# Expert phase: one weight-sum set traded for one more slot in the expert weight ring

A Trainium2 kernel in raw Bass, reviewed for correctness before it was run.

## The reference

~~~python
import math
import jax, jax.numpy as jnp
from jax import lax
import numpy as np
D_MODEL = 1024
BATCH = 1
SEQ = 256
DEPTH = 2
D_RNN = D_MODEL
N_LRU_BLOCKS = 8
LRU_BLOCK = D_RNN // N_LRU_BLOCKS
CONV_WIDTH = 4
CONV_PAD_LEFT = 1
LRU_C = 8.0
HEAD_DIM = 64
HEADS_PER_GROUP = 4
WINDOWS = (128, 512, 2048)
DILATIONS = (1, 4, 16)
N_GROUPS = len(WINDOWS)
N_ATT_HEADS = N_GROUPS * HEADS_PER_GROUP
ATT_WIDTH = N_ATT_HEADS * HEAD_DIM
ATT_OUT = HEADS_PER_GROUP * HEAD_DIM
ROT_DIM = HEAD_DIM // 4
ROPE_THETA = 500000.0
BAND_BLOCK = 64
N_BRANCHES = 2
IN_WIDTH = 2 * D_RNN + 3 * ATT_WIDTH + N_BRANCHES * D_MODEL
D_FF = 2816
N_EXPERTS = 8
TOP_K = 2
D_EXPERT = 3584
N_DENSE = (DEPTH + 1) // 2
N_MOE = DEPTH // 2
RMS_EPS = 1e-6
kernel_name = "hybrid_rglru_dilated_attn_moe_encoder"
def rms_norm(x, g):
    xf = x.astype(jnp.float32)
    y = xf * lax.rsqrt(jnp.mean(xf * xf, axis=-1, keepdims=True) + RMS_EPS)
    return (y * g.astype(jnp.float32)).astype(x.dtype)
def rotary_tables(seq_len):
    pos = jnp.arange(seq_len, dtype=jnp.float32)
    inv_freq = ROPE_THETA ** (-jnp.arange(0, ROT_DIM, 2, dtype=jnp.float32) / ROT_DIM)
    ang = pos[:, None] * inv_freq[None, :]
    return jnp.cos(ang), jnp.sin(ang)
def partial_rotary(t, cos, sin):
    half = ROT_DIM // 2
    rot = t[..., :ROT_DIM].astype(jnp.float32)
    t1, t2 = rot[..., :half], rot[..., half:]
    c, s = cos[None, :, None, :], sin[None, :, None, :]
    rotated = jnp.concatenate([t1 * c - t2 * s, t2 * c + t1 * s], axis=-1).astype(t.dtype)
    return jnp.concatenate([rotated, t[..., ROT_DIM:]], axis=-1)
def centred_depthwise_conv(x, w, b):
    S = x.shape[1]
    xp = jnp.pad(x, ((0, 0), (CONV_PAD_LEFT, CONV_WIDTH - 1 - CONV_PAD_LEFT), (0, 0)))
    y = b
    for j in range(CONV_WIDTH):
        y = y + xp[:, j:j + S] * w[j]
    return y
def _linear_scan_combine(left, right):
    a_l, b_l = left
    a_r, b_r = right
    return a_l * a_r, a_r * b_l + b_r
def rg_lru_direction(xc, w_r, b_r, w_i, b_i, lam, reverse):
    B, S, _ = xc.shape
    xb = xc.reshape(B, S, N_LRU_BLOCKS, LRU_BLOCK)
    r = jax.nn.sigmoid(jnp.einsum('bsnc,ncd->bsnd', xb, w_r.astype(jnp.float32)).reshape(B, S, D_RNN) + b_r)
    i = jax.nn.sigmoid(jnp.einsum('bsnc,ncd->bsnd', xb, w_i.astype(jnp.float32)).reshape(B, S, D_RNN) + b_i)
    log_a = -LRU_C * r * jax.nn.softplus(-lam.astype(jnp.float32))
    a = jnp.exp(log_a)
    u = jnp.sqrt(-jnp.expm1(2.0 * log_a)) * (i * xc)
    if reverse:
        a, u = jnp.flip(a, axis=1), jnp.flip(u, axis=1)
    _, h = lax.associative_scan(_linear_scan_combine, (a, u), axis=1)
    if reverse:
        h = jnp.flip(h, axis=1)
    return h
def dilated_band_attention(q, k, v, dilation, half_keys):
    B, S, H, Dh = q.shape
    L = S // dilation
    def by_residue(t):
        return t.reshape(B, L, dilation, H, Dh).transpose(0, 2, 1, 3, 4)
    qs, ks, vs = by_residue(q), by_residue(k), by_residue(v)
    C = math.gcd(L, BAND_BLOCK)
    nb = L // C
    W = C + 2 * half_keys
    pad = ((0, 0), (0, 0), (half_keys, half_keys), (0, 0), (0, 0))
    kp, vp = jnp.pad(ks, pad), jnp.pad(vs, pad)
    idx = (jnp.arange(nb) * C)[:, None] + jnp.arange(W)[None, :]
    kb = kp[:, :, idx].astype(jnp.float32)
    vb = vp[:, :, idx].astype(jnp.float32)
    qb = qs.reshape(B, dilation, nb, C, H, Dh).astype(jnp.float32)
    s = jnp.einsum('brnqhd,brnkhd->brnhqk', qb, kb) * (HEAD_DIM ** -0.5)
    rel = jnp.arange(W)[None, :] - half_keys - jnp.arange(C)[:, None]
    band = jnp.abs(rel) <= half_keys
    kpos = idx - half_keys
    in_range = (kpos >= 0) & (kpos < L)
    mask = band[None, :, :] & in_range[:, None, :]
    s = jnp.where(mask[None, None, :, None, :, :], s, -jnp.inf)
    lse = jax.nn.logsumexp(s, axis=-1)
    p = jnp.exp(s - lse[..., None])
    o = jnp.einsum('brnhqk,brnkhd->brnqhd', p, vb)
    o = o.reshape(B, dilation, L, H, Dh).transpose(0, 2, 1, 3, 4).reshape(B, S, H, Dh)
    lse = lse.transpose(0, 1, 2, 4, 3).reshape(B, dilation, L, H).transpose(0, 2, 1, 3).reshape(B, S, H)
    return o, lse
def hybrid_mixer(h, w_in, conv_w, conv_b, w_rgate, b_rgate, w_igate, b_igate, lru_lambda,
                 w_proj_lru, w_proj_att, w_out, cos, sin):
    B, S, _ = h.shape
    z = h @ w_in
    cuts = [int(c) for c in np.cumsum([D_RNN, D_RNN, ATT_WIDTH, ATT_WIDTH, ATT_WIDTH])]
    x_rnn, y_gate, q, k, v, g = jnp.split(z, cuts, axis=-1)
    xc = centred_depthwise_conv(x_rnn, conv_w, conv_b).astype(jnp.float32)
    h_fwd = rg_lru_direction(xc, w_rgate[0], b_rgate[0], w_igate[0], b_igate[0], lru_lambda[0], False)
    h_bwd = rg_lru_direction(xc, w_rgate[1], b_rgate[1], w_igate[1], b_igate[1], lru_lambda[1], True)
    lru = ((h_fwd + h_bwd) * jax.nn.gelu(y_gate.astype(jnp.float32), approximate=True)).astype(h.dtype)
    branch_lru = lru @ w_proj_lru
    q = partial_rotary(q.reshape(B, S, N_ATT_HEADS, HEAD_DIM), cos, sin)
    k = partial_rotary(k.reshape(B, S, N_ATT_HEADS, HEAD_DIM), cos, sin)
    v = v.reshape(B, S, N_ATT_HEADS, HEAD_DIM)
    outs, lses = [], []
    for grp in range(N_GROUPS):
        sl = slice(grp * HEADS_PER_GROUP, (grp + 1) * HEADS_PER_GROUP)
        o, lse = dilated_band_attention(q[:, :, sl], k[:, :, sl], v[:, :, sl],
                                        DILATIONS[grp], WINDOWS[grp] // (2 * DILATIONS[grp]))
        outs.append(o)
        lses.append(lse)
    mix = jax.nn.softmax(jnp.stack(lses, axis=0), axis=0)
    att = jnp.sum(mix[..., None] * jnp.stack(outs, axis=0), axis=0)
    branch_att = att.reshape(B, S, ATT_OUT).astype(h.dtype) @ w_proj_att
    gates = jax.nn.sigmoid(g.astype(jnp.float32)).reshape(B, S, N_BRANCHES, D_MODEL)
    merged = gates[:, :, 0] * branch_lru.astype(jnp.float32) + gates[:, :, 1] * branch_att.astype(jnp.float32)
    return merged.astype(h.dtype) @ w_out
def swiglu(h, w_gate, w_up, w_down):
    return (jax.nn.silu(h @ w_gate) * (h @ w_up)) @ w_down
def moe_swiglu(h, w_router, w_gate, w_up, w_down):
    logits = (h @ w_router).astype(jnp.float32)
    top_val, top_idx = lax.top_k(logits, TOP_K)
    top_w = jax.nn.softmax(top_val, axis=-1)
    combine = jnp.sum(jax.nn.one_hot(top_idx, N_EXPERTS, dtype=jnp.float32) * top_w[..., None], axis=-2)
    out = jnp.zeros(h.shape, jnp.float32)
    for e in range(N_EXPERTS):
        y = swiglu(h, w_gate[e], w_up[e], w_down[e]).astype(jnp.float32)
        out = out + combine[..., e:e + 1] * y
    return out.astype(h.dtype)
def setup_inputs(seed: int = 0) -> dict:
    key = jax.random.key(seed)
    ks = jax.random.split(key, 24)
    f32 = jnp.float32
    def nrm(k, shape, fan_in):
        return jax.random.normal(k, shape, f32) * (fan_in ** -0.5)
    u = jax.random.uniform(ks[10], (DEPTH, 2, D_RNN), f32, 0.9, 0.999)
    a0 = u ** (1.0 / LRU_C)
    lru_lambda = jnp.log(a0) - jnp.log1p(-a0)
    return {
        "x": jax.random.normal(ks[0], (BATCH, SEQ, D_MODEL), f32),
        "norm_mix_g": 1.0 + 0.02 * jax.random.normal(ks[1], (DEPTH, D_MODEL), f32),
        "w_in": nrm(ks[2], (DEPTH, D_MODEL, IN_WIDTH), D_MODEL),
        "conv_w": nrm(ks[3], (DEPTH, CONV_WIDTH, D_RNN), CONV_WIDTH),
        "conv_b": 0.02 * jax.random.normal(ks[4], (DEPTH, D_RNN), f32),
        "w_rgate": nrm(ks[5], (DEPTH, 2, N_LRU_BLOCKS, LRU_BLOCK, LRU_BLOCK), LRU_BLOCK),
        "b_rgate": 0.02 * jax.random.normal(ks[6], (DEPTH, 2, D_RNN), f32),
        "w_igate": nrm(ks[7], (DEPTH, 2, N_LRU_BLOCKS, LRU_BLOCK, LRU_BLOCK), LRU_BLOCK),
        "b_igate": 0.02 * jax.random.normal(ks[8], (DEPTH, 2, D_RNN), f32),
        "lru_lambda": lru_lambda,
        "w_proj_lru": nrm(ks[11], (DEPTH, D_RNN, D_MODEL), D_RNN),
        "w_proj_att": nrm(ks[12], (DEPTH, ATT_OUT, D_MODEL), ATT_OUT),
        "w_out": nrm(ks[13], (DEPTH, D_MODEL, D_MODEL), D_MODEL),
        "norm_ffn_g": 1.0 + 0.02 * jax.random.normal(ks[14], (DEPTH, D_MODEL), f32),
        "w_dense_gate": nrm(ks[15], (N_DENSE, D_MODEL, D_FF), D_MODEL),
        "w_dense_up": nrm(ks[16], (N_DENSE, D_MODEL, D_FF), D_MODEL),
        "w_dense_down": nrm(ks[17], (N_DENSE, D_FF, D_MODEL), D_FF),
        "w_router": nrm(ks[18], (N_MOE, D_MODEL, N_EXPERTS), D_MODEL),
        "w_exp_gate": nrm(ks[19], (N_MOE, N_EXPERTS, D_MODEL, D_EXPERT), D_MODEL),
        "w_exp_up": nrm(ks[20], (N_MOE, N_EXPERTS, D_MODEL, D_EXPERT), D_MODEL),
        "w_exp_down": nrm(ks[21], (N_MOE, N_EXPERTS, D_EXPERT, D_MODEL), D_EXPERT),
        "final_norm_g": 1.0 + 0.02 * jax.random.normal(ks[22], (D_MODEL,), f32),
    }
def reference(x, norm_mix_g, w_in, conv_w, conv_b, w_rgate, b_rgate, w_igate, b_igate, lru_lambda,
              w_proj_lru, w_proj_att, w_out, norm_ffn_g, w_dense_gate, w_dense_up, w_dense_down,
              w_router, w_exp_gate, w_exp_up, w_exp_down, final_norm_g):
    cos, sin = rotary_tables(x.shape[1])
    for layer in range(DEPTH):
        hn = rms_norm(x, norm_mix_g[layer])
        x = x + hybrid_mixer(hn, w_in[layer], conv_w[layer], conv_b[layer], w_rgate[layer], b_rgate[layer],
                             w_igate[layer], b_igate[layer], lru_lambda[layer], w_proj_lru[layer],
                             w_proj_att[layer], w_out[layer], cos, sin)
        hn = rms_norm(x, norm_ffn_g[layer])
        j = layer // 2
        if layer % 2 == 0:
            x = x + swiglu(hn, w_dense_gate[j], w_dense_up[j], w_dense_down[j])
        else:
            x = x + moe_swiglu(hn, w_router[j], w_exp_gate[j], w_exp_up[j], w_exp_down[j])
    return rms_norm(x, final_norm_g)
_drawn_inputs = setup_inputs
def setup_inputs(seed=0):
    import zlib
    import numpy as np
    out = dict(_drawn_inputs(seed))
    spreads = {}
    factors = {'b_rgate': 3.326, 'b_igate': 2.945, 'final_norm_g': 2.824}
    for name, (base, spread) in spreads.items():
        noise = np.random.default_rng([zlib.crc32(name.encode()), seed]).standard_normal(out[name].shape)
        drawn = base * np.exp(spread * noise) if base else spread * noise
        out[name] = __import__('jax').numpy.asarray(drawn.astype(out[name].dtype))
    for name, factor in factors.items():
        out[name] = (out[name] * factor).astype(out[name].dtype)
    return out
~~~

## The kernel before

This version passed the check below.

Parts that the change does not touch are left out, as marked.

~~~python
from collections import deque
from contextlib import ExitStack
import numpy as np
import concourse.bass as bass
from concourse import mybir
F32 = mybir.dt.float32
F32R = mybir.dt.float32r
I32 = mybir.dt.int32
ALU = mybir.AluOpType
ACT = mybir.ActivationFunctionType
AX = mybir.AxisListType
P = 128
D = 1024
KT = D // P
T = 256
TB = T // P
DEPTH = 2
CB = 512
HEADS, SLOTS, GROUPS, DH = 12, 4, 3, 64
QK = 2 * HEADS * DH
VW = HEADS * DH
WINDOWS, DILATIONS = (128, 512, 2048), (1, 4, 16)
UNITS = TB * SLOTS
PAIRS = UNITS // 2
KEYS = T + 2 * P
RES = 4
F_DENSE, F_EXP, EXPERTS = 2816, 3584, 8
EPS = 1e-6
SCALE = DH ** -0.5
NEG = -1e30
PART = 2048
HALF = PART // 2
R = 6
H = 4
LAG = 3
MIXER = ([(("x", n), "n", i) for i in range(2) for n in range(2)]
         + [(("qkv", n), "n", i) for n in range(4) for i in range(2)] + [(("qkv", 4), "h", 0)]
         + [((w, n), "n", i) for w in ("y", "g1", "g0") for n in range(2) for i in range(2)]
         + [(("lru", 0), "n", i) for i in range(2)] + [(("att", 0), "w", 0)]
         + [(("lru", 1), "n", i) for i in range(2)]
         + [(("out", n), "n", i) for n in range(2) for i in range(2)])
DSTEPS = F_DENSE // CB
STRIP = 32
GROUPS_E = 3
CAP = STRIP * GROUPS_E
LANES = P // STRIP
UNITS_E = 2
LANE_W = F_EXP // (UNITS_E * LANES)
UNIT_W = LANES * LANE_W
UNIT_TILES = LANE_W // STRIP
UNIT_PARTS = 2 * KT
def dense_order():
    out = []
    for c in range(DSTEPS + 1):
        kind, parts = ("n", 2) if c < DSTEPS else ("h", 1)
        step = [((w, c), kind, i) for w in ("gate", "up") for i in range(parts)]
        out += sorted(step, key=lambda part: part[2]) if c == 0 else step
        if c:
            out += [(("down", c - 1, n), "n", 0) for n in range(2)]
    return out[:-1] + [(("down", DSTEPS, 0), "s", 0)] + out[-1:]
IN_ORDER = (((1, 0), (1, 1), (0, 0), (0, 1), (1, 2), (0, 2), (0, 3), (1, 3)),
            ((0, 0), (0, 1), (1, 0), (0, 2), (1, 1), (0, 3), (1, 2), (1, 3)))
GATE_PARTS = [2 * (order.index((0, KT // 2 - 1)) + 1) for order in IN_ORDER]
SIDE = LANE_W // 2
PAIRS_E = KT // 2
def expert_order():
    out = [("in", u, 2 * p + k, m) for u in range(UNITS_E) for m, p in IN_ORDER[u] for k in range(2)]
    return out + [("down", d) for d in range(UNITS_E * UNIT_TILES // 2)]
E_ORDER = expert_order()
E_PARTS = len(E_ORDER)
N_IN = E_ORDER.index(("down", 0))
N_DOWN = E_PARTS - N_IN
AT_COMBINE = [2, 2, 4, 4]
WHOLE = N_DOWN // 4 * 4
HID_TURNS = TB * (P // STRIP) ** 2
PUT_OFF = 3
E_TURNS = 4
TURNED_G = GROUPS_E * (P // STRIP)
SLOW = 2
SETS = 4
AHEAD = 4
SLOTS_E = 2 * PAIRS_E + N_DOWN
PAIR_AT = [E_ORDER.index(("in", 0, kt, 0)) for kt in range(0, KT, 2)]
DOWN_AT = [N_IN + d for d in range(N_DOWN)]
assert SLOTS_E % 2 == 0
ROW_ACT = 12
ROW_DVE = 6
BY_GROUP = (2, 0, 1)
def schedule():
    steps = []
    def norm_half(k, n):
        steps.extend([("xg", k, n), ("sq", k, n)])
    norm_half(0, 0)
    steps.append(("tn", 0, 0))
    norm_half(0, 1)
    for L in range(DEPTH):
        side = {}
        def at(gap, *what):
            side.setdefault(gap, []).extend(what)
        if L == 0:
            for i in range(4):
                at(1 + i / 2, ("rate", i))
        at(3, ("evac", ("x", 0)))
        at(4, ("tx", 0), ("evac", ("x", 1)), ("conv", 0))
        at(5, ("tx", 1), ("lg", 0, 0), ("conv", 1))
        at(6, ("evac", ("qkv", 0)), ("conv", 2), ("lg", 0, 1))
        at(7, ("conv", 3), ("lg", 0, 2))
        at(8, ("evac", ("qkv", 1)), ("lg", 0, 3))
        at(10, ("evac", ("qkv", 2)))
        for i, gap in enumerate((11, 11.5, 14)):
            at(gap, ("rope", i))
        at(12, ("evac", ("qkv", 3)), ("lg", 1, 0))
        at(13, ("evac", ("qkv", 4)), ("lg", 1, 1))
        at(14, ("lg", 1, 2))
        at(14.5, ("lg", 1, 3))
        at(15, ("evac", ("y", 0)))
        at(17, ("evac", ("y", 1)))
        for (d, hf), (tanh, decay, root, scan) in zip(
                ((0, 0), (0, 1), (1, 0), (1, 1)),
                ((8, 8.5, 9.5, 10), (10.5, 11, 12, 12.5), (13.5, 14, 15, 15.5), (16.5, 17, 17.5, 18))):
            at(tanh, ("la", d, hf))
            at(decay + (d == 1 and hf == 0) / 2, ("lx", d, hf))
# ... lines 123 to 191 left out
                if ended and name == ("gate", DSTEPS):
                    steps.append(("th", L, DSTEPS - 1))
    return steps + [("rl", 0), ("tn", 2 * DEPTH - 1, 1), ("rl", 1), ("rs", 2 * DEPTH - 1)]
STEPS = schedule()
def tables():
    half_at, last_half, pair, freed, kinds = {}, {}, {}, {}, {}
    uses, ring = [0, 0, 0], {2: 0, 3: 1}
    todo = []
    for L in range(DEPTH):
        todo += [((L, n), k, i, 2) for n, k, i in MIXER]
        if L == 0:
            todo += [((L, n), k, i, 3) for n, k, i in dense_order()]
    for j, (key, kind, i, width) in enumerate(todo):
        half_at[key, i], last_half[key] = 2 * j, 2 * j + 2
        if key not in kinds:
            kinds[key] = kind
            pair[key], freed[key] = [], []
            for _ in range(2 if kind in "ws" else 1):
                if key[1][0] == "lru":
                    p = 2
                else:
                    p = ring[width] % width
                    ring[width] += 1
                pair[key].append(p)
                freed[key].append(uses[p])
                uses[p] += TB
    turn, n = {}, 0
    highs, h = {}, 0
    count = {"tn": 2, "tx": 2, "ty": 2, "tq": 1, "ap": 2, "av": 1, "tm": 2, "th": 2}
    for s in STEPS:
        if s[0] in count:
            turn[s] = n
            n += count[s[0]]
        if s[0] in ("tn", "av", "tm", "th", "tc"):
            h += count.get(s[0], 1)
            highs[s] = h
    return half_at, last_half, pair, freed, kinds, turn, n, 2 * len(todo), highs
HALF_AT, LAST_HALF, PAIR, FREED, KIND, TURN, N_TURN, N_HALF, HIGHS = tables()
STATIC_PARTS = N_HALF // 2
assert E_PARTS % SLOW == 0 and LANE_W % STRIP == 0 and UNIT_W <= PART
WIDE = R + H
RING = WIDE + 1
def wide_ring():
    loads = [(STATIC_PARTS + R - 1 - i) // R for i in range(R)] + [0] * (RING - R)
    place, value = [], []
    for m in range(EXPERTS * E_PARTS):
        p = (STATIC_PARTS + m) % R if m < R else m if m < RING else place[m - RING]
        loads[p] += 1
        place.append(p)
        value.append(16 * loads[p])
    return place, value, loads
PLACE, LANDED_AT, LOADS = wide_ring()
C_ID, C_IOTA, C_BEFORE, C_ONES = 0, P, 2 * P, 3 * P
C_MASK = 4 * P
C_COS = C_MASK + TB * KEYS
C_SIN = C_COS + TB * 8
C_LOW = C_SIN + TB * 8
C_END = C_LOW + EXPERTS * EXPERTS
V_CONVW = 0
V_CONVB = V_CONVW + DEPTH * 4 * KT
V_BR = V_CONVB + DEPTH * KT
V_BI = V_BR + DEPTH * 2 * KT
V_LAM = V_BI + DEPTH * 2 * KT
V_ROUTER = V_LAM + DEPTH * 2 * KT
V_END = V_ROUTER + KT * EXPERTS
def build(nc, stream, e_in, e_down, gates_w, x_in, norms, consts_in, vecs_in, out, tokens, table):
    with ExitStack() as ctx:
        def keep(name, shape, dt=F32, into=ctx):
            return into.enter_context(nc.sbuf_tensor(name, shape, dt))
        def sem(name):
            return ctx.enter_context(nc.semaphore(name))
        keep("front", [P, 480])
        with ExitStack() as m:
            wide = keep("wide", [P, WIDE, PART], into=m)
        raw = keep("raw", [P, R, PART])
        w_hi = keep("w_hi", [P, H, HALF], F32R)
        w_lo = keep("w_lo", [P, H, HALF], F32R)
        x = keep("x", [P, TB, D])
        with ExitStack() as m:
            sums_a = keep("sums_a", [P, SETS // 2, 4, CB], into=m)
        a_hi = keep("a_hi", [P, KT, T], F32R)
        a_lo = keep("a_lo", [P, KT, T], F32R)
        xn = keep("xn", [P, TB, D])
        gain = keep("gain", [P, D])
        const = keep("const", [P, C_END])
        vec = keep("vec", [P, V_END])
        NC = DEPTH * 2 * KT
        rate = keep("rate", [P, 3, NC])
        small = keep("small", [P, 64])
        keep("back", [P, 16])
        with ExitStack() as m:
            wg = keep("wg", [P, 2, 2, KT, P], into=m)
        with ExitStack() as m:
            sm = keep("sm", [P, 2, 2, KEYS], into=m)
            pt = [keep(f"pt{i}", [P, KEYS // P, P], into=m) for i in range(2)]
            att_hi = keep("att_hi", [P, 2, T], F32R, m)
            att_lo = keep("att_lo", [P, 2, T], F32R, m)
        with ExitStack() as m:
            picked = keep("picked", [P, 2 * TB, D], into=m)
        with ExitStack() as m:
            sums_w = keep("sums_w", [P, SETS // 2, 4, CB], into=m)
        keep("wg_place", [P, 4 * KT * P])
        arena = ExitStack()
        with arena:
            qk = keep("qk", [P, TB, QK], into=arena)
            v = keep("v", [P, TB, VW], into=arena)
            gy = keep("gy", [P, KT, T], into=arena)
            with ExitStack() as m:
                rg = keep("rg", [P, KT, T], into=m)
                ig = keep("ig", [P, KT, T], into=m)
                root = keep("root", [P, 4, T], into=m)
            with ExitStack() as m:
                qkT = keep("qkT", [P, HEADS // 2, 2, T], into=m)
                sg0 = keep("sg0", [P, TB, D], into=m)
            keep("u_place", [P, 2 * KT * T + 4 * T], into=arena)
            with ExitStack() as m:
                xT = keep("xT", [P, KT, T + 3], into=m)
                keep("xT_end", [P, 104], into=m)
                xc = keep("xc", [P, KT, T], into=m)
            with ExitStack() as m:
                lru_lo = keep("lru_lo", [P, KT, T], F32R, m)
                keep("gap", [P, 128], into=m)
                lru_hi = keep("lru_hi", [P, KT, T], F32R, m)
        with ExitStack() as m:
            hid = [keep(f"hid{i}", [P, TB, CB], into=m) for i in range(2)]
            hidT = keep("hidT", [P, 4, T], into=m)
            hT_hi = [keep(f"hT_hi{i}", [P, 4, T], F32R, m) for i in range(2)]
            hT_lo = [keep(f"hT_lo{i}", [P, 4, T], F32R, m) for i in range(2)]
        with ExitStack() as m:
            with ExitStack() as m2:
                extra = keep("extra", [P, PART], into=m2)
            xs = keep("xs", [P, TB, D], into=m)
            gTs = [keep(f"gT{i}", [P, KT, CAP], into=m) for i in range(2)]
            fetched = keep("fetched", [P, D], into=m)
            eh = [keep(f"eh{i}", [P, LANE_W], into=m) for i in range(GROUPS_E)]
            hT = keep("hT", [P, UNITS_E * UNIT_TILES, CAP], into=m)
            with ExitStack() as m2:
                spare = keep("spare", [P, 4, CB], into=m2)
            y_hi = keep("y_hi", [P, D], F32R, m)
            y_lo = keep("y_lo", [P, D], F32R, m)
            yt = keep("yt", [P, CB], into=m)
            y_end = keep("y_end", [P, CB], into=m)
# ... lines 334 to 359 left out
        bank = [ctx.enter_context(nc.psum_tensor(f"bank{i}", [P, CB], F32)) for i in range(4)]
        mid = ctx.enter_context(nc.psum_tensor("mid", [P, 2, CB], F32))
        turn = [ctx.enter_context(nc.psum_tensor(f"turn{i}", [P, CB], F32)) for i in range(2)]
# ... lines 363 to 397 left out
        s_wg = sem("gate_weights_landed")
        landed = [sem(f"part_landed{i}") for i in range(RING)]
        first_rows = sem("first_rows_of_last_sum")
        hi_ready = sem("hi_ready")
# ... lines 402 to 464 left out
        index_ready = sem("row_numbers_ready")
        stored = sem("tokens_stored")
        rows_landed = sem("expert_rows_landed")
        g_turned = sem("expert_rows_turned")
# ... lines 469 to 533 left out
        def x_done(eng, k, n, b):
            L = (k - 1) // 2
            if k == 0:
                eng.wait_ge(s_x[n], 16)
                return
            if k % 2:
                key = (L, ("out", n))
            else:
                key = (L, ("down", DSTEPS, 0) if n == 0 else ("down", DSTEPS - 1, 1))
            eng.wait_ge(pair_free[PAIR[key][0]], FREED[key][0] + b + 1)
        U0 = N_HALF
        E_LAST = EXPERTS * E_PARTS
        ROUNDS = [0, EXPERTS, 2 * EXPERTS + 1]
        def each_expert(eng, pas):
            if pas == 0:
                for e in range(EXPERTS):
                    yield e
            else:
                with eng.Fori(0, EXPERTS) as e:
                    yield e
        FETCHES = [0, EXPERTS - 1, 2 * EXPERTS - 1]
        ENDS = ((0, 0, early[0]), (1, 0, early[1]), (0, 1, early[2]), (1, 1, late[0]))
        def column(e):
            return slice(e, e + 1) if type(e) is int else bass.ds(e, 1)
        def is_first(pas, e):
            return pas == 0 and type(e) is int and e == 0
        def is_last(pas, e):
            return pas == 0 and type(e) is int and e == EXPERTS - 1
        def outputs_from(pas):
            return (-EXPERTS, 1, EXPERTS + 2)[pas]
        def turns_from(pas):
            return E_TURNS * outputs_from(pas)
        def seven(pas, e):
            return pas == 0 and not is_last(pas, e)
        def gT_of(pas, e):
            return gTs[e % 2] if pas == 0 else gTs[0]
        def weights_of(pas, i, e):
            if pas:
                return raw[:, i % SLOW, :]
            if e or i >= R:
                return place_of(PLACE[e * E_PARTS + i])
            return raw[:, PLACE[i], :]
        def place_of(p):
            return extra[:, :] if p == WIDE else wide[:, p, :]
        def set_of(n):
            n = n % SETS
            return (sums_a, sums_w)[n // (SETS // 2)][:, n % (SETS // 2), :, :]
        def gate_sets(n):
            return [set_of(m)[:, j:j + 2, :].rearrange("p j f -> p (j f)")[:, 0:LANES * SIDE].rearrange(
                "p (r f) -> p r f", r=LANES) for m in (n, n + 1) for j in (0, 2)]
        def slot_of(e, i):
            what, *which = E_ORDER[i]
            if what == "down":
                return e * SLOTS_E + 2 * PAIRS_E + which[0]
            return e * SLOTS_E + which[1]
        def split(pas, e, u):
            return seven(pas, e) and u == 0
        gate_banks = (turn[0], turn[1], *early)
        down_banks = (turn[0], turn[1], early[2])
        def part_landed(eng, pas, i, e):
            if pas == 0:
                m = e * E_PARTS + i
                eng.wait_ge(landed[PLACE[m]], LANDED_AT[m])
            else:
                p = i % SLOW
                eng.wait_ge(landed[p], 16 * (LOADS[p] + (pas - 1) * E_LAST // SLOW + i // SLOW + 1)
                            + e * (16 * E_PARTS // SLOW))
        def expert_part(i, e):
            if E_ORDER[i][0] == "in":
                return e_in[e * N_IN + i, :, :], UNIT_W
            return e_down[e * N_DOWN + (i - N_IN), :, :], PART
        block = ctx.enter_context(nc.Block())
        @block.sync
        def _(sp):
            def load(slot_, part):
                sp.dma_start(raw[:, slot_, :], stream[part, :, :]).then_inc(landed[slot_], 16)
            def load_x(n):
                sp.dma_start(x[:, :, xslice(n)], x_in.rearrange("(b p) d -> p b d", p=P)[:, :, xslice(n)]
                             ).then_inc(s_x[n], 16)
            load_x(0)
            sp.dma_start(raw[:, 0, 0:HALF], stream[0, :, 0:HALF]).then_inc(first_landed, 16)
            sp.dma_start(raw[:, 0, HALF:PART], stream[0, :, HALF:PART]).then_inc(landed[0], 16)
            load_x(1)
            for i in range(1, R):
                load(i, i)
            with sp.Fori(1, STATIC_PARTS // R) as j:
                for i in range(R):
                    sp.wait_ge(lo_ready, 2 * R * j + 2 * (i + 1) - 2 * R)
                    load(i, j * R + i)
            for part in range(STATIC_PARTS // R * R, STATIC_PARTS):
                sp.wait_ge(lo_ready, 2 * (part - R + 1))
                load(part % R, part)
            def load_expert(place, slot_, i, e):
                source, w = expert_part(i, e)
                sp.dma_start(place[:, 0:w], source).then_inc(landed[slot_], 16)
            for m in range(R):
                sp.wait_ge(lo_ready, 2 * (STATIC_PARTS + m - R + 1))
                load_expert(raw[:, PLACE[m], :], PLACE[m], m, 0)
            def expert_loads(u0):
                with sp.Fori(0, EXPERTS - 1) as e:
                    for i in range(E_PARTS):
                        sp.wait_ge(used, u0 + i + 1 + e * E_PARTS)
                        if i + SLOW < E_PARTS:
                            load_expert(raw[:, i % SLOW, :], i % SLOW, i + SLOW, e)
                        else:
                            load_expert(raw[:, i % SLOW, :], i % SLOW, i + SLOW - E_PARTS, e + 1)
                for i in range(E_PARTS - SLOW):
                    sp.wait_ge(used, u0 + E_LAST - E_PARTS + i + 1)
                    load_expert(raw[:, i % SLOW, :], i % SLOW, i + SLOW, EXPERTS - 1)
            for m in range(R, E_LAST):
                if m == WIDE:
                    sp.wait_ge(stored, 16)
                    sp.wait_ge(g_full, 2)
                else:
                    sp.wait_ge(used, U0 if m < WIDE else U0 + m - RING + 1)
                load_expert(place_of(PLACE[m]), PLACE[m], m % E_PARTS, m // E_PARTS)
            sp.wait_ge(route_ready, 1)
            n = sp.value_load(most_i[0:1, 0:1], min_val=0, max_val=T)
            with sp.If(n > CAP):
                sp.wait_ge(used, U0 + E_LAST)
                sp.dma_start(xs[:, :, :], tokens.rearrange("(b p) d -> p b d", p=P)).then_inc(xs_back, 16)
                for pas in (1, 2):
                    for i in range(SLOW):
                        sp.wait_ge(used, U0 + pas * E_LAST)
                        load_expert(raw[:, i, :], i, i, 0)
                    expert_loads(U0 + pas * E_LAST)
            for i, (b, n) in enumerate(((0, 0), (0, 1), (1, 0))):
                sp.wait_ge(done, i + 1)
                sp.dma_start(out[b * P:(b + 1) * P, xslice(n)], xn[:, b, xslice(n)]).then_inc(out_sem, 16)
            sp.wait_ge(out_sem, 16 * 2 * TB)
        @block.gpsimd
        def _(pool):
            def load_gain(k):
                pool.dma_start(gain[:, :], norms[k:k + 1, :].to_broadcast([P, D])).then_inc(s_gain, 16)
            pool.wait_ge(landed[R - 1], 16)
            pool.dma_start(wg[:, :, :, :, :].rearrange("p a b n d -> p (a b n d)"),
                           gates_w[0, :, :]).then_inc(s_wg, 16)
            pool.dma_start(const[:, P:C_END], consts_in[:, P:C_END]).then_inc(s_const, 16)
            for s in STEPS:
                if s[0] == "xg" and s[2] == 1:
                    pool.wait_ge(xn_ready, 2 * TB * (s[1] + 1))
                    load_gain(s[1] + 1)
                elif s == ("evac", 0, ("out", 0)):
                    product_done(pool, (0, ("att", 0)))
                    pool.dma_start(wg[:, :, :, :, :].rearrange("p a b n d -> p (a b n d)"),
                                   gates_w[1, :, :]).then_inc(s_wg, 16)
            pool.wait_ge(ms_ready, 2 * DEPTH)
            nc.gpsimd.memset(slot[:, :, :], -1.0).then_inc(blank, 1)
            nc.gpsimd.memset(share[:, :, :], 0.0).then_inc(blank, 1)
            nc.gpsimd.memset(selT[:, :].bitcast(F32), 0.0).then_inc(selT_ready, 1)
            for n in range(2):
                nc.gpsimd.memset(spare[:, 2 * n:2 * n + 2, :], 0.0).then_inc(selT_ready, 1)
            pool.wait_ge(s_gain, 16 * 2 * DEPTH)
            pool.wait_ge(xs_ready, 2 * TB)
            pool.dma_start(tokens.rearrange("(b p) d -> p b d", p=P), xs[:, :, :]).then_inc(stored, 16)
            nc.gpsimd.memset(y_rows[:, :], 0.0).then_inc(row_blank, 1)
            pool.wait_ge(row_blank, 1)
            pool.dma_start(table[0:1, :], y_rows[0:1, :]).then_inc(row_stored, 16)
            pool.wait_ge(stored, 16)
            def fetch(n, e):
                pool.wait_ge(index_ready, n + 1 + e)
# ... lines 695 to 1460 left out
        def _(dve):
# ... lines 1462 to 1480 left out
            def rates(stage):
                r0, r1, r2 = rate[:, 0, :], rate[:, 1, :], rate[:, 2, :]
                TERMS = 9
# ... lines 1484 to 1515 left out
            for s in STEPS:
# ... lines 1517 to 1664 left out
                elif kind == "rope":
                    _, L, i = s
                    z = qk[:, :, :].rearrange("p b (h w) -> p b h w", w=DH)
                    NH = QK // DH
# ... lines 1669 to 1672 left out
                    W = TB * NH * 8
# ... lines 1674 to 1853 left out
            def experts(pas):
# ... lines 1855 to 1934 left out
                        dve.wait_ge(w_sums_used, (e - 1) * SLOTS_E + 2 * PAIRS_E)
                    strip_sums(gT_of(pas, e)[:, :, :].rearrange("p (d c) t -> p d c t", c=2),
                               [gS[:, j, :, :] for j in range(4)], x_sums, 4 * e)
                def combine_gate(e):
                    k = e
                    g0, g1, g2, g3, _ = gate_banks
                    p1, p5, b_, c_ = (part_sum[:, j, :] for j in range(4))
                    low, high = eh[0], eh[1]
                    def pair(a):
                        return a.rearrange("p (n c) -> p n c", n=2)
                    def twice(a):
                        return a.rearrange("p (o c) -> p o c", o=1).to_broadcast([P, 2, SIDE])
                    dve.wait_ge(gate_copied, 2 * (k + 1))
                    if k:
                        dve.wait_ge(hT_turned, GROUPS_E * UNITS_E * k)
                    nc.vector.tensor_tensor(pair(low[:, :]), pair(g0[:, 0:LANE_W]), twice(p1), ALU.add).then_inc(gate_sums, 1)
                    nc.vector.tensor_tensor(c_, g2[:, SIDE:LANE_W], p5, ALU.add).then_inc(gate_sums, 1)
                    dve.wait_ge(gate_sums, 5 * k + 1)
                    nc.vector.tensor_tensor(b_, g3[:, 0:SIDE], low[:, SIDE:LANE_W], ALU.add).then_inc(gate_sums, 1)
                    dve.wait_ge(gate_sums, 5 * k + 2)
                    nc.vector.tensor_tensor(low[:, SIDE:LANE_W], low[:, SIDE:LANE_W], c_, ALU.add).then_inc(gate_sums, 1)
                    dve.wait_ge(gate_sums, 5 * k + 3)
                    nc.vector.tensor_tensor(pair(high[:, :]), pair(g1[:, 0:LANE_W]), twice(b_), ALU.add).then_inc(gate_sums, 1)
                def gating(e, u):
                    done_ = GROUPS_E * (q0 + u)
                    step_e = GROUPS_E * UNITS_E
                    dve.wait_ge(used, U0 + pas * E_LAST + (u + 1) * UNIT_PARTS + e * E_PARTS)
                    for n_, t_ in enumerate(BY_GROUP):
                        dve.wait_ge(e_silu, done_ + n_ + 1 + e * step_e)
                        nc.vector.tensor_tensor(eh[t_][:, :], late[t_][:, 0:LANE_W], eh[t_][:, :],
                                                ALU.mult).then_inc(e_hid, 1)
                    for n_, t_ in enumerate(BY_GROUP):
                        dve.wait_ge(e_hid, done_ + n_ + 1 + e * step_e)
                        nc.vector.transpose(
                            hT[:, u * UNIT_TILES:(u + 1) * UNIT_TILES, STRIP * t_:STRIP * (t_ + 1)],
                            eh[t_][:, :].rearrange("p (k f) -> p k f", f=STRIP)).then_inc(hT_turned, 1)
                def weight_sums(e, parts):
                    def first_sums(i):
                        n = slot_of(e, i)
                        if E_ORDER[i][0] == "in":
                            t1, t3, _, _ = gate_sets(n)
                            if n >= SETS:
                                dve.wait_ge(w_sums_used, n - SETS + 2)
                            upper, lower_ = (weights_of(pas, i + j, e)[:, 0:UNIT_W].rearrange("p (r f) -> p r f", r=LANES)
                                             for j in range(2))
                            part_landed(dve, pas, i, e)
                            nc.vector.tensor_tensor(t1, upper[:, :, SIDE:LANE_W], upper[:, :, 0:SIDE],
                                                    ALU.subtract).then_inc(w_first, 1)
                            part_landed(dve, pas, i + 1, e)
                            nc.vector.tensor_tensor(t3, lower_[:, :, SIDE:LANE_W], upper[:, :, SIDE:LANE_W],
                                                    ALU.subtract).then_inc(w_first, 1)
                        else:
                            blocks = weights_of(pas, i, e).rearrange("p (c n f) -> p c n f", c=2, n=2)
                            part_landed(dve, pas, i, e)
                            if n >= SETS:
                                dve.wait_ge(w_sums_used, n - SETS + 1)
                            nc.vector.tensor_tensor(set_of(n)[:, 0:2, :], blocks[:, :, 1, :], blocks[:, 0, :, :],
                                                    ALU.subtract).then_inc(w_first, 1)
                    def third_sum(i):
                        n = slot_of(e, i)
                        w_ = weights_of(pas, i, e)
                        if E_ORDER[i][0] == "in":
                            _, t3, t2, _ = gate_sets(n)
                            dve.wait_ge(w_first, n + 2)
                            nc.vector.tensor_tensor(t2, t3, w_[:, 0:UNIT_W].rearrange("p (r f) -> p r f", r=LANES)[:, :, 0:SIDE],
                                                    ALU.add).then_inc(w_second, 2)
                        else:
                            dve.wait_ge(w_first, n + 1)
                            nc.vector.tensor_tensor(set_of(n)[:, 2, :], set_of(n)[:, 1, :], w_[:, 0:CB],
                                                    ALU.add).then_inc(w_second, 1)
                    def last_sum(i):
                        n = slot_of(e, i)
                        if E_ORDER[i][0] == "in":
                            _, _, t2, t4 = gate_sets(n)
                            own_ = weights_of(pas, i + 1, e)[:, 0:UNIT_W].rearrange("p (r f) -> p r f", r=LANES)
                            dve.wait_ge(w_second, n + 2)
                            nc.vector.tensor_tensor(t4, own_[:, :, 0:SIDE], t2, ALU.subtract).then_inc(w_sums, 2)
                        else:
                            dve.wait_ge(w_second, n + 1)
                            nc.vector.tensor_tensor(set_of(n)[:, 3, :], weights_of(pas, i, e)[:, 2 * CB:3 * CB],
                                                    set_of(n)[:, 2, :], ALU.subtract).then_inc(w_sums, 1)
                    for at_, i in enumerate(parts):
                        first_sums(i)
# ... lines 2018 to 2034 left out
                for e in each_expert(dve, pas):
                    if is_last(pas, e):
                        most_reg.append(dve.value_load(most_i[0:1, 0:1], min_val=0, max_val=T))
                    if is_first(pas, e):
                        weight_sums(e, PAIR_AT[0:1])
                        gathered_sums(e)
                    if pas == 0 and e:
# ... lines 2042 to 2054 left out
                        if seven(pas, e):
                            weight_sums(e, PAIR_AT[0:1])
                        dve.wait_ge(row_act, before_a + 10)
                        nc.vector.tensor_tensor(high_0[0:CAP, :], high_0[0:CAP, :], low_0[0:CAP, :],
                                                ALU.add).then_inc(row_dve, 1)
                        dve.wait_ge(row_stored, 16 * e)
                        dve.wait_ge(row_act, before_a + 11)
                        dve.wait_ge(row_dve, before_d + 3)
                        nc.vector.tensor_tensor(y_rows[0:CAP, xslice(0)], yt[0:CAP, :], low_1[0:CAP, :],
                                                ALU.add).then_inc(row_dve, 1)
                        dve.wait_ge(row_act, before_a + 12)
                        dve.wait_ge(row_dve, before_d + 4)
                        nc.vector.tensor_tensor(y_rows[0:CAP, xslice(1)], high_0[0:CAP, :], high_1[0:CAP, :],
                                                ALU.add).then_inc(row_dve, 1)
                    elif pas:
                        output(e)
                        for m in range(4):
                            add_output(t0 + m + 1 + e * E_TURNS, m // 2, m % 2, turn[m % 2][:, :],
                                       column(e))
                    if seven(pas, e):
                        for at_ in range(1, 2 if e == 0 else PAIRS_E):
                            weight_sums(e, PAIR_AT[at_:at_ + 1])
                    dve.wait_ge(rows_turned, TURNED_G * (c0 + 1) + e * TURNED_G)
                    dve.wait_ge(selT_ready, 3)
                    nc.vector.tensor_copy(selT[0:CAP, :], rows[0:CAP, :]).then_inc(selT_ready, 1)
                    if not is_last(pas, e):
                        dve.wait_ge(g_full, 2 * (pas + 1))
                        select(column(e + 2))
                        dve.wait_ge(selT_ready, pas * EXPERTS + 4 + e)
                        turn_selection(c0 + 2, e)
                        dve.wait_ge(rows_turned, TURNED_G * (c0 + 2) + e * TURNED_G)
                        nc.vector.tensor_tensor(weighed[0:CAP, :], rows[0:CAP, :], number[0:CAP, :],
                                                ALU.mult).then_inc(index_s, 1)
                        dve.wait_ge(index_s, 2 * FETCHES[pas] + 1 + e * 2)
                        nc.vector.tensor_reduce(row_sum[0:CAP, :], weighed[0:CAP, :], AX.X,
                                                ALU.add).then_inc(index_s, 1)
                        dve.wait_ge(index_s, 2 * FETCHES[pas] + 2 + e * 2)
                        nc.vector.tensor_scalar(index[0:CAP, :], row_sum[0:CAP, :], -1.0, 0.0, ALU.add,
                                                ALU.max).then_inc(index_ready, 1)
                    if is_first(pas, e):
                        find_picks()
                    if seven(pas, e):
                        if e == 0:
                            weight_sums(e, PAIR_AT[2:4])
                        combine_gate(e)
                        gating(e, 0)
                        hidden_sums(e, 0)
                        turn_fetched(e)
                        if seven(pas, e + 1):
                            gathered_sums(e + 1)
                        weight_sums(e, DOWN_AT[0:AHEAD])
                        gating(e, 1)
                        weight_sums(e, DOWN_AT[AHEAD:N_DOWN // 2])
                        hidden_sums(e, 1)
                        weight_sums(e, DOWN_AT[N_DOWN // 2:])
                    else:
                        for u in range(UNITS_E):
                            if is_last(pas, e) and u == UNITS_E - 1:
                                add_picked()
                            gating(e, u)
                    if pas and not is_last(pas, e):
                        dve.wait_ge(used, U0 + pas * E_LAST + N_IN + e * E_PARTS)
                        turn_fetched(e)
            def ends(pas):
                y0, te = outputs_from(pas), turns_from(pas) + EXPERTS * E_TURNS
                last = slice(EXPERTS, EXPERTS + 1)
                dve.wait_ge(picked_added, 2 * TB)
                if pas == 0:
                    dve.wait_ge(rows_done, 1)
                else:
                    dve.wait_ge(used, U0 + (pas + 1) * E_LAST)
                nc.vector.tensor_copy(y_end[0:CAP, :], turn[0][0:CAP, :]).then_inc(y_dve, 1)
                dve.wait_ge(used, U0 + (pas + 1) * E_LAST)
                dve.wait_ge(y_act, 4 * (y0 + EXPERTS) + 4)
                half = yt[0:2 * STRIP, :]
                nc.vector.tensor_tensor(half, turn[1][0:2 * STRIP, :], half, ALU.add).then_inc(y_dve, 2)
                for i in range(4):
                    add_output(te + i + 1, *ENDS[i], last)
                if pas:
                    dve.wait_ge(final_sum, 4 * (pas + 1))
            def last_norm():
                dve.wait_ge(s_gain, 16 * 2 * DEPTH)
                def mean(b):
                    one = slice(b, b + 1)
                    dve.wait_ge(final_sum, TB + 1 + b)
# ... lines 2140 to 2177 left out
def part_of(w, kind, i):
    if kind == "s":
        return pack_cols(w, 2, D).reshape(P, 2, 2, CB).transpose(0, 2, 1, 3).reshape(P, PART)
    kt = {"n": 4, "h": 8, "w": 2}[kind]
    return pack_cols(w[i * kt * P:(i + 1) * kt * P], kt, w.shape[1]).reshape(P, PART)
def weight_stream(inp):
    out = np.empty((STATIC_PARTS, P, PART), np.float32)
    n = 0
    def put(*part):
# ... lines 2187 to 2223 left out
def expert_weights(inp):
# ... lines 2225 to 2229 left out
    return (np.ascontiguousarray(both).reshape(EXPERTS * N_IN, P, UNIT_W),
            np.ascontiguousarray(down).reshape(EXPERTS * N_DOWN, P, PART))
def token_order():
    return np.arange(T).reshape(T // RES, RES).transpose().reshape(T)
# ... lines 2234 to 2259 left out
def kernel(**inputs):
# ... lines 2261 to 2277 left out
    aps = [nc.dram_tensor(f"in_{k}", a.shape, mybir.dt.from_np(a.dtype), kind="ExternalInput").ap()
           for k, a in arrays.items()]
    out = nc.dram_tensor("out_x", (T, D), F32, kind="ExternalOutput").ap()
    tokens = nc.dram_tensor("tokens", (T, D), F32, kind="Internal").ap()
    table = nc.dram_tensor("table", (1 + (EXPERTS - 1) * CAP, D), F32, kind="Internal").ap()
# ... lines 2283 to 2286 left out
~~~

## The change

The change gives the expert weight stream one more buffer to prefetch into. It shrinks the rotating sets of DVE weight sums from four to three and turns the freed 2048 words per partition, in the old place of `a_lo`, into a twelfth ring slot `extra_a`. The set mapping, the reuse waits, the number of down sums made ahead and the grouping of the first expert's gate sums are adjusted so that everything fits in three sets.

~~~diff
--- before.py
+++ after.py
@@ -76,10 +76,10 @@
 PUT_OFF = 3
 E_TURNS = 4
 TURNED_G = GROUPS_E * (P // STRIP)
 SLOW = 2
-SETS = 4
-AHEAD = 4
+SETS = 3
+AHEAD = 3
 SLOTS_E = 2 * PAIRS_E + N_DOWN
 PAIR_AT = [E_ORDER.index(("in", 0, kt, 0)) for kt in range(0, KT, 2)]
 DOWN_AT = [N_IN + d for d in range(N_DOWN)]
 assert SLOTS_E % 2 == 0
@@ -229,9 +229,9 @@
 HALF_AT, LAST_HALF, PAIR, FREED, KIND, TURN, N_TURN, N_HALF, HIGHS = tables()
 STATIC_PARTS = N_HALF // 2
 assert E_PARTS % SLOW == 0 and LANE_W % STRIP == 0 and UNIT_W <= PART
 WIDE = R + H
-RING = WIDE + 1
+RING = WIDE + 2
 def wide_ring():
     loads = [(STATIC_PARTS + R - 1 - i) // R for i in range(R)] + [0] * (RING - R)
     place, value = [], []
     for m in range(EXPERTS * E_PARTS):
@@ -267,9 +267,10 @@
         w_hi = keep("w_hi", [P, H, HALF], F32R)
         w_lo = keep("w_lo", [P, H, HALF], F32R)
         x = keep("x", [P, TB, D])
         with ExitStack() as m:
-            sums_a = keep("sums_a", [P, SETS // 2, 4, CB], into=m)
+            sums_a = keep("sums_a", [P, 4, CB], into=m)
+            extra_a = keep("extra_a", [P, PART], into=m)
         a_hi = keep("a_hi", [P, KT, T], F32R)
         a_lo = keep("a_lo", [P, KT, T], F32R)
         xn = keep("xn", [P, TB, D])
         gain = keep("gain", [P, D])
@@ -288,9 +289,9 @@
             att_lo = keep("att_lo", [P, 2, T], F32R, m)
         with ExitStack() as m:
             picked = keep("picked", [P, 2 * TB, D], into=m)
         with ExitStack() as m:
-            sums_w = keep("sums_w", [P, SETS // 2, 4, CB], into=m)
+            sums_w = keep("sums_w", [P, SETS - 1, 4, CB], into=m)
         keep("wg_place", [P, 4 * KT * P])
         arena = ExitStack()
         with arena:
             qk = keep("qk", [P, TB, QK], into=arena)
@@ -573,12 +574,12 @@
             if e or i >= R:
                 return place_of(PLACE[e * E_PARTS + i])
             return raw[:, PLACE[i], :]
         def place_of(p):
-            return extra[:, :] if p == WIDE else wide[:, p, :]
+            return wide[:, p, :] if p < WIDE else (extra, extra_a)[p - WIDE][:, :]
         def set_of(n):
             n = n % SETS
-            return (sums_a, sums_w)[n // (SETS // 2)][:, n % (SETS // 2), :, :]
+            return sums_w[:, n - 1, :, :] if n else sums_a[:, :, :]
         def gate_sets(n):
             return [set_of(m)[:, j:j + 2, :].rearrange("p j f -> p (j f)")[:, 0:LANES * SIDE].rearrange(
                 "p (r f) -> p r f", r=LANES) for m in (n, n + 1) for j in (0, 2)]
         def slot_of(e, i):
@@ -640,10 +641,11 @@
                 for i in range(E_PARTS - SLOW):
                     sp.wait_ge(used, u0 + E_LAST - E_PARTS + i + 1)
                     load_expert(raw[:, i % SLOW, :], i % SLOW, i + SLOW, EXPERTS - 1)
             for m in range(R, E_LAST):
-                if m == WIDE:
-                    sp.wait_ge(stored, 16)
+                if WIDE <= m < RING:
+                    if m == WIDE:
+                        sp.wait_ge(stored, 16)
                     sp.wait_ge(g_full, 2)
                 else:
                     sp.wait_ge(used, U0 if m < WIDE else U0 + m - RING + 1)
                 load_expert(place_of(PLACE[m]), PLACE[m], m % E_PARTS, m // E_PARTS)
@@ -1972,9 +1974,9 @@
                     def first_sums(i):
                         n = slot_of(e, i)
                         if E_ORDER[i][0] == "in":
                             t1, t3, _, _ = gate_sets(n)
-                            if n >= SETS:
+                            if n + 2 > SETS:
                                 dve.wait_ge(w_sums_used, n - SETS + 2)
                             upper, lower_ = (weights_of(pas, i + j, e)[:, 0:UNIT_W].rearrange("p (r f) -> p r f", r=LANES)
                                              for j in range(2))
                             part_landed(dve, pas, i, e)
@@ -2094,9 +2096,10 @@
                     if is_first(pas, e):
                         find_picks()
                     if seven(pas, e):
                         if e == 0:
-                            weight_sums(e, PAIR_AT[2:4])
+                            weight_sums(e, PAIR_AT[2:3])
+                            weight_sums(e, PAIR_AT[3:4])
                         combine_gate(e)
                         gating(e, 0)
                         hidden_sums(e, 0)
                         turn_fetched(e)
~~~

## The check

The check is the build for the chip, then a run in the instruction-level simulator with its race detector on. The run must end, and the outputs must be finite and agree with the reference within bounds. The ways it can end:

A. it passes
B. a data race: two accesses to the same memory (SBUF, PSUM or DRAM) that nothing orders, a PSUM bank conflict among them
C. a semaphore race: a wait that different increments can meet, or an increment or clear that is not ordered with a wait and can change what the wait sees
D. deadlock or hang: instructions wait on each other for ever, whether the build finds the cycle, the simulator stops, or the run times out
E. NaN or inf turns up in an output or on the way
F. wrong values: finite, but they differ from the reference by more than the check allows
G. a read of memory that was never written or still holds another tile's data, or an access out of bounds
H. the build refuses the kernel: no space, an operand or instruction that the hardware rules do not allow, or a check of the builder such as low-precision accumulation
I. the chip stops the program with an error

## The review, before the run

**Sizes and aliases.** The old `sums_a` took 2·4·512 = 4096 words, the size of `a_hi` plus `a_lo`. Now `sums_a` (2048) lies over `a_hi` and `extra_a` (2048) over `a_lo`. `sums_w` is `[P, SETS - 1, 4, CB]`, still two sets, so `wg_place` still fits. `set_of` returns `[P,4,CB]` in both branches. `place_of` covers p = 10 and 11.

**Ring.** E_PARTS = 46. STATIC_PARTS counts to 101, so parts 0–5 go to slots 5,0,1,2,3,4. Parts 6–11 go to slots 6–11, and part m ≥ 12 reuses the place of part m−12. SP waits `U0 + m - RING + 1` = U0+m−11, which is exactly part m−12 used. `landed`, `LOADS` and `LANDED_AT` all follow RING. Slot 11 has its own semaphore, first met at 16. Passes 1 and 2 take `LOADS[p]` from the same table.

**First load of `extra_a`.** SP waits `g_full` ≥ 2. The gather behind `g_full` should depend on routing, and routing on the router products, the likely last readers of the turned activations. In the old version DVE already overwrote the `a_lo` half at pair 0, before `gathered_sums(0)`, so that memory was dead by then. The code that increments `g_full` is not shown. The slot now stays live through expert 7, later than the old sums. The shown code has no other tenant there.

**Set 1 moves to `sums_w`.** Pair 0 now writes the `wg` place one call earlier. Its earlier tenants there (`wg`, `sm`, `pt`, `att_*`) belong to layer 1's mixer, which DVE has long waited past. `picked` also lies there, but its rows should need expert 6's finished table.

**Set reuse, SLOTS_E = 22.**
- A gate pair at n takes sets n and n+1 mod 3, last held by slots n−3 and n−2. It waits `w_sums_used` ≥ n−1.
- n=0 skips the wait; n=2 waits 1; n=4 waits 3; n=6 waits 5. The guard `n + 2 > SETS` correctly catches n=2, whose second set is set 0.
- If PE adds 2 per pair, the odd waits are met at 2, 4 and 6, which is still safe.
- Downs wait n−2, so slot n−3 is free. Expert 1's first pair, n=22, waits 21, so slot 20 is used.

**Deadlock, the main risk.**
- Expert 0's pair 1 now waits for PE to use pair 0. PE needs only pair 0's sums and `gathered_sums(0)`, both issued earlier.
- Pair 3 needs pair 2 used, so one call with `PAIR_AT[2:4]` could issue pair 3's first sums before pair 2's last sum. The split into two calls removes that.
- For later experts the loop already calls one pair at a time. Row evacuation and `gathered_sums` precede pair 1.
- `DOWN_AT[0:AHEAD]` runs before `gating(e, 1)`, so no down can have been used yet. Slots 8, 9 and 10 wait 6, 7 and 8, all gate slots. AHEAD = 4 would have hung, and 3 fits.
- `DOWN_AT[3:7]` ends at n=14, waiting 12, so down 3 is used before `hidden_sums(e, 1)`. Downs 0–6 belong to unit 0, so that holds if PE trails by at most three downs.
- Inside one call of four or seven downs, `last_sum` must trail `first_sums` by no more than two parts. The first/third/last structure suggests exactly that, but the loop tail is not shown.

**Least trust.** The PE's order of sum products is the weakest place. If it waited for two pairs or four downs at once, or put products off too far, three sets would hang. The AHEAD change and the split call suggest that these dependences were followed.

**Numerics and build.** The arithmetic is unchanged. "In" parts read only 0:UNIT_W, and down parts fill all 2048 words, so there is no unwritten read. One more semaphore is allocated, and SBUF size is unchanged.

A 0.72, B 0.05, C 0.02, D 0.13, E 0.01, F 0.03, G 0.02, H 0.02, I 0.00

Forecast: A

## The result

The version passed the check. It also gave the right result on a Trainium2 chip.

## An earlier try

An earlier version of this change deadlocked:

~~~text
DeadlockException: Deadlock detected!
simulate(): machine quiescent with 46 timeline(s) still parked — deadlock:
  core 0 I-16527: parked on SemWait { wait: SyncWait { sync_type: semaphore, id: 190, ant_name: Some("weight_sums_used"), wait_mode: sem_ge_imm, wait_value: Some(5), wait_reg: None }, receive_overhead_ns: 11 }
  core 0 I-186: parked on SemWait { wait: SyncWait { sync_type: semaphore, id: 127, ant_name: Some("halves_used"), wait_mode: sem_ge_imm, wait_value: Some(214), wait_reg: None }, receive_overhead_ns: 0 }
  core 0 I-18887: parked on DeviceAcquire { device: Engine { engine: Activation, component: WAIT_STAGE }, role: OTHER, parts: DeviceParts { mask: 65535, mode: 0 } }
  core 0 I-2061: parked on SemWait { wait: SyncWait { sync_type: semaphore, id: 206, ant_name: Some("output_rows_vector_steps"), wait_mode: sem_ge_imm, wait_value: Some(6), wait_reg: None }, receive_overhead_ns: 8 }
  core 0 I-3334: parked on SemWait { wait: SyncWait { sync_type: semaphore, id: 127, ant_name: Some("halves_used"), wait_mode: sem_ge_imm, wait_value: Some(216), wait_reg: None }, receive_overhead_ns: 8 }
[cut]
~~~

From that version to this one:

~~~diff
--- before.py
+++ after.py
@@ -2091,19 +2091,20 @@
                         nc.vector.tensor_reduce(row_sum[0:CAP, :], weighed[0:CAP, :], AX.X,
                                                 ALU.add).then_inc(index_s, 1)
                         dve.wait_ge(index_s, 2 * FETCHES[pas] + 2 + e * 2)
                         nc.vector.tensor_scalar(index[0:CAP, :], row_sum[0:CAP, :], -1.0, 0.0, ALU.add,
                                                 ALU.max).then_inc(index_ready, 1)
                     if is_first(pas, e):
                         find_picks()
                     if seven(pas, e):
                         if e == 0:
-                            weight_sums(e, PAIR_AT[2:4])
+                            weight_sums(e, PAIR_AT[2:3])
+                            weight_sums(e, PAIR_AT[3:4])
                         combine_gate(e)
                         gating(e, 0)
                         hidden_sums(e, 0)
                         turn_fetched(e)
                         if seven(pas, e + 1):
                             gathered_sums(e + 1)
                         weight_sums(e, DOWN_AT[0:AHEAD])
                         gating(e, 1)
                         weight_sums(e, DOWN_AT[AHEAD:N_DOWN // 2])
~~~

## Which parts matter

Each of these was run through the same check:

- the change without its part at lines 80 to 81 (from `SETS = 4`) of the kernel before: failed with a data race ("RaceCondition: Single-core race (core 0) / WRITE(sums_w) without proper synchronization with prior op READ(xs) that updates tokens_stored to 16, but this WRITE only waited on tokens_stored >= 0. The prior op is SDMA packets on SWDGE queue 0 (qPoolDynamic) engines 0,1,2,3,4,5,6,7,8,9,10,11,12,13,14,15 (#7 on engine 0). / Prior Instruction I-2051 :  PL DMACopy wait:S[scaled_tokens_ready]>=4 out=[dt.float32@tokens_set:[[1024, 128], [131072, 2], [1, 1024]]] in=[dt.float32@xs_set:[[2048, 128], [1024, 2], [1, 1024]]] queue=qPoolDynamic mode=Copy oob_is_err=Tru")
- the change without its part at lines 233 to 233 (from `RING = WIDE + 1`) of the kernel before: passed the check
- the change without its part at lines 644 to 645 (from `if m == WIDE:`) of the kernel before: passed the check

## Why

**Three sets in turn.** One expert uses `SLOTS_E` = 22 slots: 8 for gate sums and 14 for down sums. A gate pair at slot n writes sets n and n+1 modulo 3. Their last holders were slots n−3 and n−2, so the right wait is for n−1 slots used, which is `dve.wait_ge(w_sums_used, n - SETS + 2)`. A down at slot n waits for n−2, which frees slot n−3.

The guard had to move with the constant. Pair 1 sits at n = 2, and its second set is set 0, which holds pair 0's first sums. `if n + 2 > SETS:` makes it wait for 1. The old `if n >= SETS:` would have skipped that wait and let `third_sum` write over sums the PE may still read (not run).

**The split call.** At most 4 slots can be used before pair 2 is. Pair 3, at n = 6, waits for 5 under three sets; under four it waited for 4.

In the earlier try, `weight_sums(e, PAIR_AT[2:4])` handled pairs 2 and 3 in one call. In DVE order, pair 3's first sums come before pair 2's last sum. The first sums are the waiter. The holder is the PE's use of pair 2, which needs that later last sum from the same queue.

The tool message shows the parked wait: `weight_sums_used` at value 5. Among the DVE lines shown, only expert 0's pair 3 gives 5. The only difference to the version that passed is the split into two calls, so that pair decides the point. The order inside the call is read from this, as the end of its loop is left out.

**Size and number of sets go together.** `sums_w` is now `[P, SETS - 1, 4, CB]`. With three sets it takes 2·2048 = 4096 words, exactly `wg_place`. With `SETS` left at 4 it takes 6144 and runs 2048 words into the memory behind, where `xs` starts, since `extra` is released before `xs` is placed.

The run with lines 80 to 81 left out shows just this: `WRITE(sums_w)` against `READ(xs)`, with nothing waited for on `tokens_stored`.

**The new slot.** `extra_a` lies over `a_lo`. Part 11 is its first load. Its `g_full` wait is in the new branch, but the run without that branch passed. There, part 11 waits only for `used` at U0 + 11 − 12 + 1 = U0. What still holds it is SP's queue order: part 10 has waited for `stored` and `sp.wait_ge(g_full, 2)` just before. The repeated wait is therefore redundant.

**The ring.** Part m ≥ 12 takes the place of part m−12 and waits for `U0 + m - RING + 1`, the count at which part m−12 has been used. `LANDED_AT` follows from the same `RING`. With `RING` left at 11 the version also passed, because slot 11 is then never named: the larger ring is not needed for correctness.

**Downs ahead.** Slots 8, 9 and 10 wait for 6, 7 and 8, all gate slots, as four downs did under four sets.

**Not settled.** No run changes `AHEAD` alone; the run with both constants old stops at the race. No run drops `g_full` entirely, and its increments are left out, so that it covers the last reads of `a_lo` rests on the passing run with the race detector.

## On a chip

The result on a Trainium2 chip was also right, but one right run shows one timing only. The Trainium skill's page "DMA: Bandwidth & Descriptors" warns that two DMAs in flight on one semaphore can satisfy a wait early. In the code shown, each ring slot has its own `landed` semaphore and its next load waits for `used` (for `lo_ready` in the static stream and for expert parts 0 to 5), so that case should not arise here.

## The review in hindsight

The forecast was right. The deciding step was counting the slots: "Pair 3 needs pair 2 used, so one call with `PAIR_AT[2:4]` could issue pair 3's first sums before pair 2's last sum. The split into two calls removes that." The earlier try hung at exactly that wait, with value 5.

There is one real flaw. The review says of `DOWN_AT[0:AHEAD]` that it "runs before `gating(e, 1)`, so no down can have been used yet", and that "AHEAD = 4 would have hung". The premise does not give the conclusion. `gating(e, 0)` and `hidden_sums(e, 0)` stand before that call, and downs 0 to 6 belong to unit 0. Whether the PE could use down 0 by then depends on PE lines that are left out, and `AHEAD` = 4 with three sets was not run. What the code does show is that with 3 the waits are 6, 7 and 8, gate slots all, so none of them needs a down to be used.

The review is right that SP waits for `g_full` before the first load of `extra_a`. It did not note that SP's wait before part 10 already covers that load, in line with the passing run without that branch.

## What to carry to other kernels

When a set of rotating buffers gets smaller, work every reuse wait out again with numbers, the first wrap included. Check for each wait that whatever the freeing of the buffer needs from the waiting queue is issued on that queue before the wait: a call that batches several items can be fine with four buffers and hang with three. Where an allocation's size is written in terms of the count, check that it still ends inside its place, since with `SETS` left at 4 two more kilowords of sums ran into a tensor that a DMA reads, with nothing ordering the two. A wait on an in-order issuing queue also holds back every DMA issued later there until its condition is met, but it does not order those DMAs among themselves.
